# A change to a kernel

A Trainium2 kernel in raw Bass. Each change is traced through the code before it is run; then its result is given, and at the end why.

## The inputs

From the reference program:

~~~python
D_MODEL = 2048
BATCH = 1
SEQ = 256
DEPTH = 2
PLE_DIM = 256
ROPE_THETA = 10000.0
NORM_EPS = 1e-6
Q_BLOCK = 128
NEG = -1e30
FORCE = 1e6
GLA_HEADS = 8
GLA_DK = 64
GLA_DV = 128
GLA_GATE_RANK = 16
GLA_TAU = 16.0
GLA_CHUNK = 64
MLA_HEADS = 8
MLA_Q_RANK = 512
MLA_KV_RANK = 512
MLA_NOPE = 128
MLA_ROPE = 64
MLA_V = 128
NSA_HEADS = 16
NSA_KV_GROUPS = 4
NSA_HPG = NSA_HEADS // NSA_KV_GROUPS
NSA_HEAD_DIM = 128
NSA_CMP_LEN = 32
NSA_CMP_STRIDE = 16
NSA_SEL_LEN = 64
NSA_SEL_TOPK = 16
NSA_WINDOW = 512
NSA_SEL_QCHUNK = 32
FFN_HIDDEN = -(-8 * D_MODEL // (3 * 256)) * 256
AB_SPLITS = (GLA_HEADS * GLA_DK, GLA_HEADS * GLA_DK, GLA_HEADS * GLA_DV, GLA_HEADS * GLA_DV,
             GLA_GATE_RANK, MLA_Q_RANK, MLA_KV_RANK, MLA_ROPE)
AB_IN = sum(AB_SPLITS)
AB_MIX = GLA_HEADS * GLA_DV + MLA_HEADS * MLA_V
NSA_KV_W = NSA_KV_GROUPS * NSA_HEAD_DIM
NSA_SPLITS = (NSA_HEADS * NSA_HEAD_DIM,) + (NSA_KV_W,) * 6 + (3 * NSA_HEADS,)
NSA_IN = sum(NSA_SPLITS)
~~~

The reference program's inputs, by name, type and shape:

~~~text
x: float32 [1, 256, 2048]
p: float32 [2, 1, 256, 256]
positions: int32 [1, 256]
ln_mix_pre: float32 [2, 2048]
ln_mix_post: float32 [2, 2048]
ln_ffn_pre: float32 [2, 2048]
ln_ffn_post: float32 [2, 2048]
ab_w_in: float32 [1, 2048, 4176]
gla_w_alpha_up: float32 [1, 16, 512]
gla_b_alpha: float32 [1, 512]
gla_norm_w: float32 [1, 128]
mla_q_norm_w: float32 [1, 512]
mla_w_uq: float32 [1, 512, 1536]
mla_kv_norm_w: float32 [1, 512]
mla_w_ukv: float32 [1, 512, 2048]
ab_w_out: float32 [1, 2048, 2048]
nsa_w_in: float32 [1, 2048, 5168]
nsa_b_gate: float32 [1, 48]
nsa_cmp_pos: float32 [1, 2, 32, 128]
nsa_cmp_w1: float32 [1, 2, 4096, 128]
nsa_cmp_w2: float32 [1, 2, 128, 128]
nsa_w_out: float32 [1, 2048, 2048]
ffn_w_gate: float32 [2, 2048, 5632]
ffn_w_up: float32 [2, 2048, 5632]
ffn_w_down: float32 [2, 5632, 2048]
ple_w_gate: float32 [2, 2048, 2048]
ple_b_gate: float32 [2, 2048]
ple_w_proj: float32 [2, 256, 2048]
~~~

## The kernel

This version passes the check below. Parts that the changes do not touch are left out, as marked.

~~~python
from contextlib import ExitStack
import numpy as np
import concourse.bass as bass
from concourse import mybir
from concourse.alu_op_type import AluOpType as ALU
F32 = mybir.dt.float32
F32R = mybir.dt.float32r
U32 = mybir.dt.uint32
I32 = mybir.dt.int32
ACT = mybir.ActivationFunctionType
AX = mybir.AxisListType
P = 128
D = 2048
SEQ = 256
NT = SEQ // P
KC = D // P
FFN = 5632
PLE = 256
# ... lines 19 to 31 left out
ZC0, ZC1, ZC2, QG, UQN, UQR, UKK, UKV, KG, VG, GG, OUT0 = 0, 1, 2, 3, 4, 6, 7, 9, 11, 12, 14, 16
FFN0 = OUT0 + 6
GROUPS = (4, 4, 3)
FFN_SLOTS = sum(2 * n + 4 for n in GROUPS)
L1 = FFN0 + FFN_SLOTS + 6
SKC, SVC, SKS, SW1, SKW, SVS, SVW, SGT, SQ, OUT1 = (L1 + i for i in (0, 1, 2, 3, 4, 5, 6, 7, 8, 12))
FFN1 = OUT1 + 6
OUTS, FFNS = (OUT0, OUT1), (FFN0, FFN1)
# ... lines 40 to 45 left out
TQ = {}
_n = 0
for _name, _k in (("mix0", 8), ("cqkv", 4), ("gla", 4), ("p0", 1), ("ffn0", 8), ("hid0", 22), ("ple0", 8),
                  ("mix1", 8), ("p1", 1), ("ffn1", 8), ("hid1", 22), ("ple1", 8)):
    TQ[_name] = _n
# ... lines 51 to 54 left out
def ffn_base(layer, g):
    return FFNS[layer] + sum(2 * n + 4 for n in GROUPS[:g])
MLA_STEPS = 4
# ... lines 58 to 82 stand in the diff
    return 1 if UQN <= s < KG or any(s in p for p in PROJ) else 4
BASE = [0]
for _s in range(NSLOTS):
# ... lines 86 to 101 stand in the diff
    def loop(self, s):
        self.less = 4 * s - BASE[s]
    def __call__(self, s):
# ... lines 105 to 115 left out
        self.eng, self.sem, self.n, self.i, self.per, self.base = eng, sem, 0, None, 0, 0
# ... lines 117 to 126 left out
def build(nc, T):
# ... lines 128 to 131 left out
    nsa_in, nsa_out = rows(T["nsa_w_in"][0]), rows(T["nsa_w_out"][0])
# ... lines 133 to 139 left out
    with ctx:
# ... lines 141 to 146 left out
        def sem(name):
            return ctx.enter_context(nc.semaphore(name))
# ... lines 149 to 165 left out
        ss = sb("ss", [P, NT, 4])
# ... lines 167 to 169 left out
        rt = sb("rt", [P, 2, 512])
# ... lines 171 to 211 left out
        Fm, PJ = zt("Fm", 0, [P, NT, D]), zt("PJ", 16384, [P, NT, D])
        Eb, Hb = zt("Eb", 32768, [P, NT, 512]), zt("Hb", 36864, [P, NT, 512])
        wbc, pp = zt("wbc", 40960, [P, D]), zt("pp", 49152, [P, NT, PLE])
        PXh, PXl = zt("PXh", 51200, [P, 2, SEQ], F32R), zt("PXl", 53248, [P, 2, SEQ], F32R)
        XA, XB, PX = (XAh, XAl), (XBh, XBl), (PXh, PXl)
        XIN, XMID = (XA, XB), (XB, XA)
        PG = ctx.enter_context(nc.psum_tensor("PG", [P, 2, NT, 512], F32))
        MB = ctx.enter_context(nc.psum_tensor("MB", [P, 4, 512], F32))
# ... lines 220 to 225 left out
        evac_a, evac_v = sem("evac_a"), sem("evac_v")
# ... lines 227 to 232 left out
        sq_done = sem("sq_done")
        mul_done = sem("mul_done")
# ... lines 235 to 238 left out
        end_add, end_tanh = sem("end_add"), sem("end_tanh")
        zn_ok, kr_ok, qr_ok = sem("zn_ok"), sem("kr_ok"), sem("qr_ok")
# ... lines 241 to 246 stand in the diff
        ga_ps, ga_t, ga_n, ga_l, ga_ok = (sem(n) for n in ("ga_ps", "ga_t", "ga_n", "ga_l", "ga_ok"))
        gb_ps, ge_a, ge_v = sem("gb_ps"), sem("ge_a"), sem("ge_v")
# ... lines 249 to 269 left out
        def _(sp):
# ... lines 271 to 280 left out
            def unit(s, j, src, kc, ncol):
                if not (isinstance(s, int) and U(s) + j < 4):
                    sp.wait_ge(lo_ready, U(s) + (j - 3))
                place = U.place(s, j)
                dst = raw[:, place, 0:kc * ncol].rearrange("p (c n) -> p c n", c=kc)
                sp.dma_start(dst, src).then_inc(raw_in[place], 16)
            def k_units(s, w, col, ncol=512, kc=4, c0=0, wrap=KC):
                for j in range(4):
                    c = (c0 + j * kc) % wrap
                    unit(s, j, w[:, c:c + kc, bass.ds(col, ncol)], kc, ncol)
            for n, s in enumerate((ZC0, ZC1, ZC2)):
                for j in range(4):
                    if n == 0:
                        c = slice(512 * j, 512 * j + 512)
                        sp.dma_start(h[:, :, c], x_d[:, :, c]).then_inc(x_in[j], 16)
                    unit(s, j, ab_in[:, 4 * j:4 * j + 4, 3072 + W_ZC * n:3072 + W_ZC * n + W_ZC], 4, W_ZC)
                if n == 0:
                    for dst, src in start:
                        sp.dma_start(dst, src, allow_slow_non_contiguous=True).then_inc(start_in, 16)
                    for dst, src in late:
                        sp.dma_start(dst, src).then_inc(const_in, 16)
            k_units(QG, ab_in, 0)
            for n in range(7):
                src = uq[:, :, 512 * n:512 * n + 512] if n < 3 else ukv[:, :, 512 * (n - 3):512 * (n - 3) + 512]
                unit(UQN + n, 0, src, 4, 512)
            for n in range(5):
                k_units(KG + n, ab_in, 512 * (n + 1))
            for layer in range(2):
                if layer == 0:
                    for n in range(4):
                        k_units(OUTS[0] + n, ab_out, 512 * n, c0=8)
                else:
# ... lines 313 to 321 stand in the diff
                for g, n in enumerate(GROUPS):
                    b, p0 = ffn_base(layer, g), sum(GROUPS[:g])
                    with sp.Fori(0, n) as i:
                        k_units(i * 2 + b, wg[layer], i * 512 + 512 * p0)
                        k_units(i * 2 + (b + 1), wu[layer], i * 512 + 512 * p0)
                    with sp.Fori(0, 4) as i:
                        k_units(i + (b + 2 * n), wd[layer], i * 512, kc=n, c0=4 * p0, wrap=FFN)
                for i in (2, 3):
                    unit(PROJ[layer][i], 0, plp[layer][:, 0:2, 512 * i:512 * i + 512], 2, 512)
                U.loop(GATE[layer])
                with sp.Fori(0, 4) as i:
# ... lines 333 to 346 left out
            for i in range(3):
                sp.wait_ge(h_ok, 5 + i)
                sp.dma_start(out_d[:, :, 512 * i:512 * i + 512], h[:, :, 512 * i:512 * i + 512]).then_inc(out_st, 16)
            for m in range(NT):
                sp.wait_ge(h_ok, 8 + m)
                sp.dma_start(out_d[:, m, 1536:D], h[:, m, 1536:D]).then_inc(out_st, 16)
            sp.wait_ge(out_st, 80)
# ... lines 354 to 396 left out
        @block.tensor
        def _(pe):
# ... lines 399 to 408 stand in the diff
                            t = nc.tensor.transpose(MB[:, k, o:o + P], src(2 * b + c, m), ident[:, :])
                    t.then_inc(tx_ps, 1)
            def unit(s, j, X, kc=4, ncol=512, need=None, par=None, pos=None, banks=None, fine=False, mid=None, half=False):
                pe.wait_ge(hi_ready, U(s) + (j + 1))
                par = s % 2 if par is None else par
                pos = j if pos is None else pos
                bank = (lambda m: PG[:, par, m, 0:ncol]) if banks is None else banks
                k = U.place(s, j) % 2
                def product(x, w, c, m):
                    chunk = max(pos, 0) * kc + c
                    return mm(bank(m), X[x][:, chunk, m * P:(m + 1) * P], w[:, k, c * ncol:(c + 1) * ncol],
                              start=x == 0 and w is wh and c == 0 and pos in (0, -1),
                              stop=w is wl and c == kc - 1 and pos in (3, -1))
                for c in range(kc):
                    if need is not None and (c == 0 or fine and c == 2):
                        pe.wait_ge(tx_hi, need - 1 + c // 2 if fine else need)
                    for m in range(NT):
                        last = product(0, wh, c, m)
                if mid and mid[0] == 1:
                    mid[1]()
                if need is not None:
                    pe.wait_ge(tx_lo, need)
                if half:
                    pe.wait_ge(lo_ready, U(s) + (j + 1))
                    for m in range(NT):
                        for x, w in ((1, wh), (0, wl)):
                            for c in range(kc):
                                last = product(x, w, c, m)
                        if m == 0:
                            last.then_inc(half_done, 1)
                else:
                    for x, w in ((1, wh), (0, wl)):
                        if w is wl:
                            pe.wait_ge(lo_ready, U(s) + (j + 1))
                        for c in range(kc):
                            for m in range(NT):
                                last = product(x, w, c, m)
                        if x == 1 and mid and mid[0] == 2:
                            mid[1]()
                last.then_inc(unit_done, 1)
# ... lines 449 to 461 left out
            def banks_free(s):
                if isinstance(s, int) and s < 2:
                    return
                pe.wait_ge(evac_a, s - 1)
                pe.wait_ge(evac_v, s - 1)
            def mla_step(t):
                if t:
                    pe.wait_ge(att_v, t)
                if t > 1:
                    pe.wait_ge(pt_sb, min(t - 1, MLA_STEPS))
# ... lines 472 to 496 left out
            def nsa_step(t):
                if t == 0:
                    pe.wait_ge(kt_sb, 4)
                if 2 <= t:
                    g, j = (t - 2) // 4, (t - 2) % 4
                    pe.wait_ge(pt_sb, MLA_STEPS + t - 1)
# ... lines 503 to 512 left out
                if t in CP_STEP:
                    pe.wait_ge(cs_ok, CP_STEP[t] + 1)
# ... lines 515 to 518 left out
                if t < NSA_STEPS:
                    g, j = t // 4, t % 4
                    if t:
                        pe.wait_ge(mx_ok, MLA_STEPS + t)
# ... lines 523 to 530 left out
                if 1 <= t <= NSA_STEPS:
# ... lines 532 to 534 left out
                    pe.wait_ge(pct_sb, sum(c <= t for c in CP_STEP))
# ... lines 536 to 628 left out
            def gap(s, j):
# ... lines 630 to 635 left out
                if (s, j) == (UQR + 2, 0):
# ... lines 637 to 639 left out
                    pe.wait_ge(tx_lo, TQ["gla"])
# ... lines 641 to 645 left out
                if (s, j) in MLA_AT:
                    t = MLA_AT[(s, j)]
                    if t == 0:
                        pe.wait_ge(qrt_sb, 1)
                        pe.wait_ge(evac_a, UKK + 2)
                        pe.wait_ge(evac_v, UKK + 2)
                    if t == 2:
                        pe.wait_ge(evac_a, UKV + 2)
                        pe.wait_ge(evac_v, UKV + 2)
                    mla_step(t)
                if (s, j) in GLA_AT:
                    if GLA_AT[(s, j)] == 0:
                        pe.wait_ge(att_v, MLA_STEPS + 2)
                    gla_gap(GLA_AT[(s, j)])
                if (s, j) == (OUT0, 1):
                    pe.wait_ge(go_ok, 1)
                    transpose_in(lambda c, m: gg[:, m, c * P:(c + 1) * P], 4, TQ["gla"], 4)
# ... lines 663 to 669 stand in the diff
                    if k == 1:
                        pe.wait_ge(evac_a, SVC + 1)
                    if k:
# ... lines 673 to 675 left out
                if (s, j) == (SW1 + 1, 2):
                    pe.wait_ge(ge_ok, 1)
                    pe.wait_ge(tx_lo, TQ["p1"])
# ... lines 679 to 718 left out
            def crossing(pr, X, q, ready, need=None):
# ... lines 720 to 722 left out
                def ready_and_free(b, m):
                    if b in (2, 3):
                        pe.wait_ge(evac_a, pr + 1)
# ... lines 726 to 730 left out
            for s in range(1, OUT0):
                banks_free(s)
                for j in range(units(s)):
# ... lines 734 to 743 left out
                    if (s, j) == (QG, 3):
                        pe.wait_ge(tx_lo, TQ["gla"])
                    gap(s, j)
            for layer in range(2):
                s0 = OUTS[layer]
                if layer == 0:
                    banks_free(s0)
                    for j in range(4):
                        if j == 0:
                            pe.wait_ge(att_v, MLA_STEPS + 2)
                        if j >= 2:
                            pe.wait_ge(tx_lo, TQ["gla"] + 2 * j - 2)
                        unit(s0, j, XB)
                        gap(s0, j)
                else:
                    for n, (panel, part) in enumerate(OUT_UNITS):
                        if part == 0:
                            nsa_guard(OUT1 + panel)
                            banks_free(OUT1 + panel)
# ... lines 763 to 769 stand in the diff
                q = TQ[f"ffn{layer}"]
                crossing(PROJ[layer][0], XIN[layer], q, updated(20 * layer), need=q)
                U.loop(FFNS[layer])
                for g, n in enumerate(GROUPS):
                    b = ffn_base(layer, g)
                    q0 = TQ[f"hid{layer}"] + 2 * sum(GROUPS[:g])
                    def hid_in(p):
                        pe.wait_ge(evac_v, p * 2 + (b + 2))
# ... lines 778 to 842 left out
        def _(act):
# ... lines 844 to 848 left out
            def split(s, j, w=None):
                w = w or width(s)
                place = U.place(s, j)
                act.wait_ge(raw_in[place], U.landed(s, j))
# ... lines 853 to 862 stand in the diff
                        for c in range(2):
                            k = 2 * b + c
                            last = A(X[:, c0 + k, :], src[:, c * SEQ:(c + 1) * SEQ], ACT.Copy,
                                     scale=vcol[:, col + k:col + k + 1])
                        last.then_inc(tx_hi, 1)
            def fresh_slot(s, X, name, col=None, after=lambda j: None, first=0):
                for j in range(first, 4):
                    split(s, j)
                    split_in(X, 2, TQ[name], 0, col, 2 * j, 4)
                    after(j)
            def norm_sums(k):
# ... lines 874 to 879 left out
                for m in range(NT):
                    A(Fm[:, m, :], h[:, m, :], ACT.Square, accum_out=ss[:, m, 0:1]).then_inc(ssq, 1)
            def scaled(dst, src, k):
                A(dst, src, ACT.Copy, scale=rsd[:, k, 0:1]).then_inc(evac_a, 1)
# ... lines 884 to 903 left out
            def nsa_stage(t):
                if t >= 2:
                    act.wait_ge(pv_done, MLA_STEPS + t - 1)
                    A(XMID[1][0][:, t - 2, :], MB[:, 2, 0:SEQ], ACT.Copy).then_inc(o_hi, 1)
# ... lines 908 to 913 left out
                if 1 <= t <= NSA_STEPS:
                    act.wait_ge(pt_done, MLA_STEPS + t)
                    A(PT1[:, :, :], MB[:, 2:4, 0:384], ACT.Copy).then_inc(pt_sb, 1)
            def gla_stage(k):
# ... lines 918 to 923 left out
                if k == 1:
# ... lines 925 to 927 left out
                    A(rt[:, :, :], MB[:, 2:4, :], ACT.Exp).then_inc(ge_a, 1)
# ... lines 929 to 940 left out
            def evac(s):
                act.wait_ge(unit_done, U.end(s))
                src = PG[:, s % 2, 0, :]
                if s in (ZC0, ZC1, ZC2):
                    if s == ZC0:
                        act.wait_ge(pw_done, 1)
                    scaled(zc[:, 0, W_ZC * s:W_ZC * (s + 1)], src[:, 0:W_ZC], 0)
                elif s in (UQN, UQN + 1, UKK, UKK + 1):
                    t, c = (QnT, 4 * (s - UQN)) if s < UKK else (KnT, 4 * (s - UKK))
                    A(flat(t[:, c:c + 2, :]), src, ACT.Copy).then_inc(evac_a, 1)
                elif s in (GG, GG + 1):
                    act.wait_ge(ge_v, 1)
                    if s == GG + 1:
                        act.wait_ge(evac_v, GG + 1)
                    act.wait_ge(rs_ok, 1)
                    for m in range(NT):
                        last = A(rt[:, m, :], PG[:, s % 2, m, :], ACT.Tanh, scale=rsh[:, 0, m:m + 1])
                    last.then_inc(evac_a, 1)
                elif s in COPY0:
                    t, c = COPY0[s]
                    w = shape_of(s)[1]
                    if s in (UKV, UKV + 1):
                        A(t[:, 0, c:c + w], src[:, 0:w], ACT.Copy).then_inc(evac_a, 1)
                    else:
                        scaled(t[:, 0, c:c + w], src[:, 0:w], 0 if s < L1 else 2)
                elif s == SVC:
                    act.wait_ge(pw_done, POW.index("mix1") + 1)
                    scaled(KB[:, 1, 0, :], src, 2)
                elif s == SW1:
                    act.wait_ge(ge_x, 1)
                    A(GU[:, :, :], GU[:, :, :], ACT.Tanh, scale=GELU_C / 2).then_inc(ge_e, 1)
                    act.drain().then_inc(evac_a, 1)
                elif s == SGT:
                    act.wait_ge(evac_v, SGT + 1)
                    A(gates[:, :, :], gates[:, :, :], ACT.Tanh, scale=0.5).then_inc(gx_e, 1)
                    act.drain().then_inc(evac_a, 1)
                else:
                    act.drain().then_inc(evac_a, 1)
            def at_gap(k):
                if k == (QG, 2):
                    act.wait_ge(tx_ps, TQ["cqkv"] + 1)
# ... lines 982 to 995 left out
                if k == (OUT0, 1):
                    split_in(XBh, 4, TQ["gla"], 8, banks=4)
                    act.wait_ge(go_ok, 1)
# ... lines 999 to 1005 stand in the diff
                    A(flat((kcT, vcT, ksT, kwT)[n][:, :, :]), flat(MB[:, 2:4, :]), ACT.Copy).then_inc(kt_sb, 1)
                if k == (SW1 + 2, 2):
                    act.wait_ge(c2_ps, 1)
                    A(flat(KcT[:, :, :]), MB[:, 0, 0:P], ACT.Copy).then_inc(c2_a, 1)
                for op, g in NSA_AT.get(k, ()):
                    if op == "qt":
                        act.wait_ge(qt_ps, g + 1)
                        A(flat(QT[:, g % 2, :, :]), flat(PG[:, (SQ + g) % 2, :, :]), ACT.Copy).then_inc(qt_sb, 1)
                    if op == "cs":
                        act.wait_ge(cs_in, g + 1)
# ... lines 1016 to 1022 stand in the diff
            def stage(s, j):
                if j == evac_stage(s):
                    evac(s - 1)
                if (s, j) == (ZC1, 1):
                    act.wait_ge(ang_ok, 1)
                    A(sinT[:, :, :], ang[:, :, :], ACT.Sin)
                    A(cosT[:, :, :], kk[:, :, :], ACT.Sin).then_inc(trig_ok, 1)
                for k in STAGED_ACT.get((s, j), ()):
                    at_gap(k)
                if (s, j) in ((SKC + 1, 3), (SVC + 1, 3)):
                    n = s - SKC - 1
                    act.wait_ge(bt_ok, n + 1)
                    A(BL[:, n, :, 0, :], BT[:, :, :], ACT.Copy).then_inc(bh_ok, 1)
# ... lines 1036 to 1050 left out
            split_in(XAh, 2, TQ["mix0"], 0, 0, 0, 4)
# ... lines 1052 to 1054 left out
            for s in range(1, OUT0 + 1):
                for j in range(units(s)):
                    split(s, j)
                    stage(s, j)
            stage(OUT0, 4)
            for layer in range(2):
                s0 = OUTS[layer]
# ... lines 1062 to 1070 stand in the diff
                        for j in range(4):
                            split(i + (s0 + 1), j)
# ... lines 1073 to 1087 stand in the diff
                    src = PG[:, pr[i] % 2, :, :] if i % 2 else MB[:, 2:4, :]
                    A(PJ[:, :, i * 512:i * 512 + 512], src, ACT.Copy).then_inc(evac_a, 1)
                split(pr[0], 0, 1024)
                s = s0 + 3
                act.wait_ge(half_done, 2 * layer + 1)
                A(rt[:, 0, :], PG[:, s % 2, 0, :], ACT.Square, accum_out=ss[:, 0, 3:4]).then_inc(sq_done, 1)
                act.wait_ge(unit_done, U.end(s))
                A(rt[:, 1, :], PG[:, s % 2, 1, :], ACT.Square, accum_out=ss[:, 1, 3:4]).then_inc(evac_a, 1)
                split(pr[1], 0, 1024)
                act.wait_ge(evac_v, s + 1)
# ... lines 1098 to 1103 left out
                for g, n in enumerate(GROUPS):
                    b = ffn_base(layer, g)
                    q0 = TQ[f"hid{layer}"] + 2 * sum(GROUPS[:g])
                    def gate_tanh(s):
                        act.wait_ge(unit_done, U.end(s))
                        act.wait_ge(evac_v, s)
# ... lines 1110 to 1113 left out
                        last.then_inc(evac_a, 1)
                    def down_panel(i, g, d):
                        s = i + d
                        if g == 0:
                            act.wait_ge(unit_done, U.end(s))
                            A(Fm[:, 0, bass.ds(i * 512, 512)], PG[:, s % 2, 0, :], ACT.Copy).then_inc(evac_a, 1)
                            return
                        act.drain().then_inc(evac_a, 1)
                        if g == 2:
                            act.wait_ge(add_done, i + (4 * layer + 1))
                            A(rt[:, 0, :], Fm[:, 0, bass.ds(i * 512, 512)], ACT.Square,
                              scale=rsq[:, 1 + 2 * layer, 0:1], accum_out=ss[:, 0, bass.ds(i, 1)]).then_inc(sq_done, 1)
                            act.wait_ge(evac_v, s + 1)
                            A(rt[:, 1, :], Fm[:, 1, bass.ds(i * 512, 512)], ACT.Square,
                              scale=rsq[:, 1 + 2 * layer, 1:2], accum_out=ss[:, 1, bass.ds(i, 1)]).then_inc(sq_done, 1)
# ... lines 1129 to 1139 left out
                    with act.Fori(0, n - 1) as i:
# ... lines 1141 to 1143 left out
                        act.drain().then_inc(evac_a, 1)
# ... lines 1145 to 1156 left out
                    act.drain().then_inc(evac_a, 1)
# ... lines 1158 to 1166 left out
                def gate_panel(i):
                    act.wait_ge(evac_v, i + (gt0 + 1))
                    A(Eb[:, :, :], Eb[:, :, :], ACT.Tanh, scale=0.5).then_inc(evac_a, 1)
# ... lines 1170 to 1198 left out
                for i in range(4):
# ... lines 1200 to 1202 left out
                            gate_panel(i)
                    split_in(XIN[1][0], 2, TQ["mix1"], 0, 32, 2 * i, 4)
# ... lines 1205 to 1215 stand in the diff
            step = Steps(v, dve_step)
            U = Ring()
            def flat(t):
                return t.rearrange("p a t -> p (a t)")
            def split(s, j, w=None):
                v.wait_ge(hi_ready, U(s) + (j + 1))
                w = w or width(s)
                place = U.place(s, j)
# ... lines 1224 to 1233 stand in the diff
                                        ALU.subtract).then_inc(tx_lo, 1)
                    else:
                        for c in range(2):
                            k = 2 * b + c
                            last = V.scalar_tensor_tensor(
                                X[1][:, c0 + k, :], src[:, c * SEQ:(c + 1) * SEQ], vcol[:, col + k:col + k + 1],
                                X[0][:, c0 + k, :].bitcast(F32), ALU.mult, ALU.subtract)
                        last.then_inc(tx_lo, 1)
# ... lines 1242 to 1264 left out
            def scaled(dst, src, k):
                V.tensor_scalar(dst, src, rsd[:, k, 1:2], None, ALU.mult).then_inc(evac_v, 1)
# ... lines 1267 to 1278 left out
            def rope(src, dst, cos, sin, hd, done, par_sem):
                for m in range(NT):
                    n = 512 // (2 * hd)
                    a, b = (rt[:, k, :].rearrange("p (h x e) -> p h x e", x=2, e=hd) for k in range(2))
                    cs, sn = (t[:, m, ::64 // hd].rearrange("p (h x e) -> p h x e", h=1, x=1)
# ... lines 1284 to 1297 left out
            def softmax(t, SP, scale, gate=None, meanwhile=lambda: None):
                v.wait_ge(s_done, t + 1)
# ... lines 1300 to 1306 stand in the diff
                v.wait_ge(exp_ok, t + 1)
                step(V.reciprocal(sm[:, 8:12], sm[:, 4:8]))
# ... lines 1309 to 1326 left out
            def nsa_stage(t, meanwhile):
                if t >= 2:
                    v.wait_ge(o_hi, MLA_STEPS + t - 1)
# ... lines 1330 to 1335 left out
            def gla_stage(k):
# ... lines 1337 to 1343 left out
                if k == 1:
                    v.wait_ge(evac_a, KG + 1)
# ... lines 1346 to 1351 left out
                    V.tensor_tensor(kg[:, :, :], kg[:, :, :], rt[:, :, :], ALU.mult).then_inc(ge_v, 1)
# ... lines 1353 to 1391 left out
            def evac(s):
                v.wait_ge(unit_done, U.end(s))
                cur[0] = s
                par = s % 2
# ... lines 1396 to 1398 left out
                elif s in (UQN, UQN + 1, UKK, UKK + 1):
                    t, c = (QnT, 4 * (s - UQN)) if s < UKK else (KnT, 4 * (s - UKK))
                    V.tensor_copy(flat(t[:, c + 2:c + 4, :]), src).then_inc(evac_v, 1)
# ... lines 1402 to 1405 left out
                elif s in (GG, GG + 1):
                    v.wait_ge(evac_a, s + 1)
                    c = 512 * (s - GG)
                    V.scalar_tensor_tensor(gg[:, :, c:c + 512], rt[:, :, :], 1.0, PG[:, par, :, :],
                                           ALU.add, ALU.mult).then_inc(evac_v, 1)
                    v.wait_ge(evac_v, s + 1)
# ... lines 1412 to 1417 left out
                elif s in COPY0:
                    t, c = COPY0[s]
                    w = shape_of(s)[1]
                    if s in (UKV, UKV + 1):
                        V.tensor_copy(t[:, 1, c:c + w], src[:, 0:w]).then_inc(evac_v, 1)
                    else:
                        scaled(t[:, 1, c:c + w], src[:, 0:w], 0 if s < L1 else 2)
                elif s == SVC:
                    scaled(KB[:, 1, 1, :], src, 2)
                    v.wait_ge(evac_v, s + 1)
# ... lines 1428 to 1441 left out
                elif s == SW1:
                    step(V.tensor_copy(GU[:, :, :], PG[0:60, par, :, P:2 * P]))
                    V.tensor_tensor(GX[:, :, :], PG[0:60, par, :, 0:P], GU[:, :, :], ALU.add).then_inc(evac_v, 1)
                    v.wait_ge(evac_v, s + 1)
# ... lines 1446 to 1451 left out
                elif s == SGT:
# ... lines 1453 to 1457 left out
                    last.then_inc(evac_v, 1)
                    v.wait_ge(gx_e, 1)
                    step(V.tensor_scalar(gates[:, :, :], gates[:, :, :], 1.0, 0.5, ALU.add, ALU.mult))
            def lowrank_sums(k):
                for m in range(NT):
                    x = zc[:, m, 16 + 512 * k:528 + 512 * k]
                    step(V.tensor_tensor_reduce(out=rt[:, 0, :], in0=x, in1=x, scale=1.0, scalar=0.0,
                                                op0=ALU.mult, op1=ALU.add,
                                                accum_out=pwi[:, 2 * k + m:2 * k + m + 1]))
# ... lines 1467 to 1473 left out
            def rope_kr():
                v.wait_ge(trig_ok, 1)
                for m in range(NT):
                    x = zc[:, m, 1040:1104].rearrange("p (x e) -> p x e", x=2)
                    a, b = (rt[:, k, 0:64].rearrange("p (x e) -> p x e", x=2) for k in range(2))
                    cs, sn = (t[:, m, ::2].rearrange("p (x e) -> p x e", x=1).broadcast_to([P, 2, 32])
# ... lines 1480 to 1489 left out
            def compressed(g):
# ... lines 1491 to 1498 left out
                col = lambda k: cst[:, k, :].rearrange("p (a n) -> p a n", n=1).broadcast_to([P, 8, 16])
                step(V.tensor_reduce(cst[:, 0, :], c8, AX.X, ALU.max))
                V.tensor_tensor(c8, c8, col(0), ALU.subtract).then_inc(cs_in, 1)
# ... lines 1502 to 1532 left out
            def at_gap(k):
                if k == (QG, 2):
                    split_in(XB, 4, TQ["cqkv"], 0, 64)
                if k in MLA_AT:
                    mla_stage(MLA_AT[k])
                if k in GLA_AT:
                    gla_stage(GLA_AT[k])
# ... lines 1540 to 1546 stand in the diff
                        last = V.tensor_copy(GE[:, kv, :, 0:NCMP], MB[:, 0, 64 * kv:64 * kv + 60].rearrange(
                            "p (g n) -> p g n", g=4))
                    last.then_inc(gl_ok, 1)
# ... lines 1550 to 1556 left out
                for op, g in NSA_AT.get(k, ()):
                    if op == "cs":
                        compressed(g)
                    if op == "st":
# ... lines 1561 to 1567 stand in the diff
                    angles()
                    norm_ready(0)
                if (s, j) == (SKC + 1, 0):
                    norm_stats(2)
                    norm_ready(2)
                    for m in range(NT):
                        for t in (cosT, sinT):
                            last = V.tensor_scalar(t[:, m, :], t[:, m, :], rsd[:, 2, m:m + 1], None, ALU.mult)
                    step(last)
                if (s, j) == (ZC2, 2):
                    v.wait_ge(evac_a, ZC1 + 1)
                    lowrank_sums(0)
                if (s, j) == (QG, 1):
                    v.wait_ge(evac_a, ZC2 + 1)
                    lowrank_sums(1)
                    V.tensor_scalar(pwi[:, 0:4], pwi[:, 0:4], 1.0 / 512, EPS, ALU.mult, ALU.add).then_inc(pw_req, 1)
                if (s, j) == (QG, 2):
                    lowrank_scale()
                if (s, j) == (QG, 3):
                    rope_kr()
                if (s, j) == (OUT0, 1):
# ... lines 1589 to 1594 stand in the diff
                    if n:
                        v.wait_ge(bh_ok, 1)
                    src = (kcT, vcT)[n][:, :, :].rearrange("p g (n l) -> p l g n", l=16)
                    for a in range(2):
                        c = 32 * n + 16 * a
                        pos = posT[:, c:c + 16].rearrange("p (l g n) -> p l g n", g=1, n=1).broadcast_to([P, 16, 4, 15])
                        last = V.tensor_tensor(BT[:, 16 * a:16 * a + 16, :].rearrange("p l (g n) -> p l g n", g=4),
                                               src[:, :, :, a:a + 15], pos, ALU.add)
                    last.then_inc(bt_ok, 1)
                    v.wait_ge(bh_ok, n + 1)
                    v.wait_ge(bt_ok, n + 1)
                    V.tensor_tensor(BL[:, n, :, 1, :], BT[:, :, :], BL[:, n, :, 0, :].bitcast(F32),
                                    ALU.subtract).then_inc(bl_ok, 1)
# ... lines 1608 to 1610 left out
            for j in range(1, 4):
                split(0, j)
                split_in(XA, 2, TQ["mix0"], 0, 0, 2 * j, 4)
            for s in range(1, OUT0 + 1):
                for j in range(units(s)):
                    split(s, j)
                    stage(s, j)
            stage(OUT0, 4)
            for layer in range(2):
                s0 = OUTS[layer]
                def mixer_panel(i, done=None):
                    s = i + s0
# ... lines 1623 to 1631 stand in the diff
                        for j in range(4):
                            split(i + (s0 + 1), j)
# ... lines 1634 to 1646 stand in the diff
                    V.tensor_tensor(Fm[:, 1, 1536:D], PG[:, s % 2, 1, :], wbc[:, 1536:D], ALU.mult).then_inc(evac_v, 1)
                    split(pr[1], 0, 1024)
                    v.wait_ge(evac_v, s + 1)
                    v.sem_inc(evac_v, 2)
                split(pr[0], 0, 1024)
                v.wait_ge(half_done, 2 * layer + 1)
                v.wait_ge(sq_done, 12 * layer + 4)
                V.tensor_tensor(Fm[:, 0, 1536:D], PG[:, s % 2, 0, :], wbc[:, 1536:D], ALU.mult).then_inc(mul_done, 1)
                v.wait_ge(mul_done, 4 * layer + 4)
                v.wait_ge(evac_a, s + 1)
# ... lines 1657 to 1661 left out
                for g, n in enumerate(GROUPS):
                    b = ffn_base(layer, g)
                    q0 = TQ[f"hid{layer}"] + 2 * sum(GROUPS[:g])
                    def silu(s):
                        v.wait_ge(evac_a, s + 1)
                        V.scalar_tensor_tensor(Eb[:, :, :], Eb[:, :, :], 1.0, PG[:, b % 2, :, :],
                                               ALU.add, ALU.mult).then_inc(evac_v, 1)
                    def hidden(s):
                        v.wait_ge(unit_done, U.end(s))
                        v.wait_ge(evac_v, s)
                        V.tensor_tensor(Hb[:, :, :], Eb[:, :, :], PG[:, (b + 1) % 2, :, :],
                                        ALU.mult).then_inc(evac_v, 1)
                    def down_panel(i, g, d):
# ... lines 1675 to 1677 left out
                        if g == 0:
                            V.tensor_copy(Fm[:, 1, c], PG[:, s % 2, 1, :]).then_inc(evac_v, 1)
# ... lines 1680 to 1683 left out
                        V.tensor_tensor(Fm[:, 1, c], PG[:, s % 2, 1, :], Fm[:, 1, c], ALU.add).then_inc(evac_v, 1)
                    def weigh(i):
                        c = bass.ds(i * 512, 512)
                        v.wait_ge(wbc_in, 16 * (3 * layer + 2))
                        for m in range(NT):
                            v.wait_ge(sq_done, i * 2 + (12 * layer + 5 + m))
# ... lines 1690 to 1740 left out
                def gate_add(i):
# ... lines 1742 to 1746 left out
                    V.tensor_tensor(Eb[:, 1, :], PG[:, s % 2, 1, :], wbc[:, c], ALU.add).then_inc(evac_v, 1)
                def gate_mul(i):
                    s, c = i + gt0, bass.ds(i * 512, 512)
                    v.wait_ge(evac_a, s + 1)
# ... lines 1751 to 1762 left out
                V.tensor_tensor(Fm[:, 0, c], PG[:, s % 2, 0, :], Fm[:, 0, c], ALU.add).then_inc(add_done, 1)
                v.wait_ge(unit_done, U.end(s))
                V.tensor_tensor(Fm[:, 1, c], PG[:, s % 2, 1, :], Fm[:, 1, c], ALU.add).then_inc(evac_v, 1)
                v.wait_ge(evac_v, s + 1)
                v.sem_inc(evac_v, 2)
                v.wait_ge(sq_done, 12 * layer + 12)
# ... lines 1769 to 1773 left out
                if layer == 1:
# ... lines 1775 to 1784 left out
                    def end_in(m):
                        V.tensor_tensor(Eb[:, m, :], PG[:, s % 2, m, :], wbc[:, c], ALU.add).then_inc(end_add, 1)
# ... lines 1787 to 1801 left out
                for i in range(4):
                    for j in range(4):
                        if j == 1:
                            gate_add(i)
                        split(gt0 + 1 + i, j)
# ... lines 1807 to 1817 stand in the diff
    nc = bacc.Bacc("TRN2", target_bir_lowering=False, num_devices=1, dynamic_dma_scratch_size=1024)
    arrays, tensors = {}, {}
# ... lines 1820 to 1835 left out
~~~

## The check

Each version is built for the chip and then run in the instruction-level simulator with its race detector on. The run must end, and the outputs must be finite and agree with the reference within bounds. A version can fail by a data race, a semaphore race, a deadlock, NaN or inf, wrong values, a read of memory that it has not written, or a refusal by the build. The simulator fills memory that was never written with NaN and refuses most reads of bytes that still belong to an earlier tile. The race detector takes semaphore waits and drains, with what follows from them, as order. Queue order serves between TensorE's matmuls and transposes, except in the row-tile case below; on another engine it does not order a compute instruction's write after an earlier compute instruction's read, whatever the distance. It also counts as data races, when nothing orders them, two engines on one PSUM bank and 32-partition quadrant, reads included; two matmuls from different row tiles of one tiling mode into one bank and quadrant; and two Pool instructions in which different Q7 cores both read or both write the same 16 partitions, the cores being counted from each operand's start partition. A wait on an engine's compute instruction covers its earlier compute instructions. Most reads of SBUF or PSUM bytes last written under another tensor's name are refused, padding included.

## Change 1, to the kernel above

~~~diff
--- before.py
+++ after.py
@@ -58,25 +58,19 @@
 NSA_STEPS = 16
 MLA_AT = {(UKV + 2, 1): 0, (UKV + 2, 3): 1, (UKV + 3, 1): 2, (UKV + 3, 3): 3, (UKV + 4, 1): 4, (UKV + 4, 3): 5}
 def nsa_plan():
-    plan, t = {}, 0
-    for g in range(3):
-        for j in range(4):
-            ops = [("qt", g)] if j == 1 else [("cs", g)] if j == 2 else []
-            if (g, j) >= (0, 3):
-                ops.append(("st", t))
-                t += 1
-            plan[(SQ + 1 + g, j)] = ops
-    plan[(SQ + 3, 3)] += [("st", t)]
-    plan[(OUT1, 0)] = [("qt", 3), ("st", t + 1)]
-    plan[(OUT1, 1)] = [("cs", 3), ("st", t + 2)]
-    for k, gap in enumerate(((OUT1, 2), (OUT1, 3), (OUT1, 3), (OUT1 + 1, 0), (OUT1 + 1, 1), (OUT1 + 1, 1))):
-        plan.setdefault(gap, []).append(("st", t + 3 + k))
-    assert t + 3 + k == NSA_STEPS + 1
+    plan = {}
+    for g in range(4):
+        plan[(SQ + 1 + g, 1) if g < 3 else (OUT1, 0)] = [("qt", g)]
+        plan[(SQ + 1 + g, 2) if g < 3 else (OUT1, 1)] = [("cs", g)]
+    gaps = [(s, j) for s in range(SQ + 1, OUT1 + 2) for j in range(4)][2:]
+    assert len(gaps) == NSA_STEPS + 2
+    for t, gap in enumerate(gaps):
+        plan.setdefault(gap, []).append(("st", t))
     return plan
 NSA_AT = nsa_plan()
-PP_AT = {(OUT0, 2): 0, (OUT1 + 1, 2): 1}
-OUT_UNITS = ((0, 0), (0, 1), (1, 0), (1, 1), (0, 2), (1, 2), (0, 3), (1, 3))
-CP_STEP = {0: 0, 4: 1, 8: 2, 12: 3}
+PP_AT = {(OUT0, 2): 0, (OUT1 + 2, 2): 1}
+OUT_UNITS = ((0, 0), (0, 1), (1, 0), (1, 1), (0, 2), (1, 2), (2, 0), (2, 1), (2, 2), (0, 3), (1, 3), (2, 3))
+CP_STEP = {1: 0, 5: 1, 9: 2, 13: 3}
 GLA_AT = {(GG, 1): 0, (GG, 2): 1, (GG, 3): 2, (GG + 1, 0): 3, (GG + 1, 1): 4, (GG + 1, 2): 5}
 KT_AT = {(SKC + 1, 1): 0, (SVC + 1, 1): 1, (SKS + 1, 1): 2, (SKW + 1, 1): 3}
 def units(s):
@@ -86,16 +80,16 @@
     BASE.append(BASE[-1] + units(_s))
 def staged(prompt):
     plan = {}
-    for slots in (range(QG, OUT0 + 1), range(L1, OUT1 + 2)):
+    for slots in (range(QG, OUT0 + 1), range(L1, OUT1 + 3)):
         run = [(s, j) for s in slots for j in range(units(s))]
         for x, gap in enumerate(run):
             at = x + (1 if gap[0] in prompt else 2)
             plan.setdefault(run[at] if at < len(run) else (slots[-1], 4), []).append(gap)
     return plan
 STAGED_ACT = staged((QG, GG, GG + 1, OUT0))
-STAGED_DVE = staged((QG, GG, GG + 1, OUT0) + tuple(range(SQ + 1, OUT1 + 2)))
+STAGED_DVE = staged((QG, GG, GG + 1, OUT0) + tuple(range(SQ + 1, OUT1 + 3)))
 def evac_stage(s):
-    return None if s in (0, L1, OUT1 + 1) else 0 if QG < s <= KG else 1
+    return None if s in (0, L1, OUT1 + 1, OUT1 + 2) else 0 if QG < s <= KG else 1
 class Ring:
     def __init__(self):
         self.less = 0
@@ -241,6 +235,7 @@
         al_ps, al_sb = sem("al_ps"), sem("al_sb")
         qrt_ps, kz_ok, qrt_sb = sem("qrt_ps"), sem("kz_ok"), sem("qrt_sb")
         s_done, pt_done, pv_done = sem("s_done"), sem("pt_done"), sem("pv_done")
+        s_read = sem("s_read")
         mx_ok, exp_ok, o_hi = sem("mx_ok"), sem("exp_ok"), sem("o_hi")
         pt_sb = sem("pt_sb")
         att_v, p_ok, head_ok = sem("att_v"), sem("p_ok"), sem("head_ok")
@@ -313,9 +308,7 @@
                     for n, (panel, part) in enumerate(OUT_UNITS):
                         unit(OUT1 + n // 4, n % 4,
                              nsa_out[:, 4 * part:4 * part + 4, 512 * panel:512 * panel + 512], 4, 512)
-                    U.loop(OUT1)
-                    with sp.Fori(0, 2) as i:
-                        k_units(i + (OUT1 + 2), nsa_out, i * 512 + 1024)
+                    k_units(OUT1 + 3, nsa_out, 1536)
                 for i in range(2):
                     unit(PROJ[layer][i], 0, plp[layer][:, 0:2, 512 * i:512 * i + 512], 2, 512)
                 U.loop(FFNS[layer])
@@ -399,10 +392,10 @@
             mm = nc.tensor.matmul
             pstep = Steps(pe, pe_step)
             U = Ring()
-            def transpose_in(src, n, q, banks=2):
+            def transpose_in(src, n, q, banks=2, bank0=0):
                 for b in range(n):
                     pe.wait_ge(tx_lo, q + (b - 1 if banks == 2 else 0))
-                    k = b % banks
+                    k = bank0 + b % banks
                     for c in range(2):
                         for m in range(NT):
                             o = c * SEQ + m * P
@@ -663,7 +656,7 @@
                 if (s, j) in PP_AT:
                     layer = PP_AT[(s, j)]
                     pe.wait_ge(pp_in, 16 * layer + 16)
-                    transpose_in(lambda c, m: pp[:, m, c * P:(c + 1) * P], 1, TQ[f"p{layer}"])
+                    transpose_in(lambda c, m: pp[:, m, c * P:(c + 1) * P], 1, TQ[f"p{layer}"], bank0=3 * layer)
                 if (s, j) in KT_AT:
                     k = KT_AT[(s, j)]
                     pe.wait_ge(ke_ok, k + 1)
@@ -763,7 +756,7 @@
                         pe.wait_ge(head_ok, 4 * part + 4)
                         unit(OUT1 + n // 4, n % 4, XMID[1], par=(OUT1 + panel) % 2, pos=part)
                         gap(OUT1 + n // 4, n % 4)
-                for s in range(s0 + 1 + layer, s0 + 4):
+                for s in range(s0 + 1 + 2 * layer, s0 + 4):
                     banks_free(s)
                     for j in range(4):
                         unit(s, j, XMID[layer], half=(s, j) == (s0 + 3, 3))
@@ -853,10 +846,10 @@
                 if not (isinstance(s, int) and U(s) + j < 2):
                     act.wait_ge(unit_done, U(s) + (j - 1))
                 A(wh[:, place % 2, 0:w], raw[:, place, 0:w], ACT.Copy).then_inc(hi_ready, 1)
-            def split_in(X, n, q, c0, col=None, b0=0, banks=2):
+            def split_in(X, n, q, c0, col=None, b0=0, banks=2, bank0=0):
                 for b in range(b0, b0 + n):
                     act.wait_ge(tx_ps, q + (b + 1))
-                    src = MB[:, b % banks, :]
+                    src = MB[:, bank0 + b % banks, :]
                     if col is None:
                         A(flat(X[:, bass.ds(c0 + 2 * b, 2), :]), src, ACT.Copy).then_inc(tx_hi, 1)
                     else:
@@ -999,7 +992,7 @@
                     act.dma_start(wbc[:, :], T["ln_mix_post"][0:1, :].broadcast_to([P, D])).then_inc(wbc_in, 16)
                     act.dma_start(pp[:, :, :], p_d[0]).then_inc(pp_in, 16)
                 if k in PP_AT:
-                    split_in(PXh, 1, TQ[f"p{PP_AT[k]}"], 0)
+                    split_in(PXh, 1, TQ[f"p{PP_AT[k]}"], 0, bank0=3 * PP_AT[k])
                 if k in KT_AT:
                     n = KT_AT[k]
                     act.wait_ge(kt_ps, n + 1)
@@ -1016,7 +1009,7 @@
                         A(csc[:, :, :, :], csc[:, :, :, :], ACT.Exp).then_inc(cs_e, 1)
                     if op == "st":
                         nsa_stage(g)
-                if k == (OUT1 + 1, 1):
+                if k == (OUT1 + 1, 3):
                     act.wait_ge(head_ok, NSA_STEPS)
                     act.dma_start(wbc[:, :], T["ln_mix_post"][1:2, :].broadcast_to([P, D])).then_inc(wbc_in, 16)
                     act.dma_start(pp[:, :, :], p_d[1]).then_inc(pp_in, 16)
@@ -1062,9 +1055,10 @@
                 def mixer_panel(i, done=None):
                     s = i + s0
                     act.wait_ge(unit_done, done or U.end(s))
-                    A(rt[:, 0, :], PG[:, s % 2, 0, :], ACT.Square, accum_out=ss[:, 0, bass.ds(i, 1)]).then_inc(sq_done, 1)
+                    src = MB if layer and i == 2 else PG[:, s % 2, :, :]
+                    A(rt[:, 0, :], src[:, 0, :], ACT.Square, accum_out=ss[:, 0, bass.ds(i, 1)]).then_inc(sq_done, 1)
                     act.wait_ge(mul_done, i + (4 * layer + 1))
-                    A(rt[:, 1, :], PG[:, s % 2, 1, :], ACT.Square, accum_out=ss[:, 1, bass.ds(i, 1)]).then_inc(evac_a, 1)
+                    A(rt[:, 1, :], src[:, 1, :], ACT.Square, accum_out=ss[:, 1, bass.ds(i, 1)]).then_inc(evac_a, 1)
                 U.loop(s0)
                 if layer == 0:
                     with act.Fori(0, 3) as i:
@@ -1073,15 +1067,12 @@
                             if j == 1:
                                 mixer_panel(i)
                 else:
-                    for s in (OUT1 + 2, OUT1 + 3):
-                        for j in range(4):
-                            split(s, j)
-                            if (s, j) == (OUT1 + 2, 0):
-                                mixer_panel(0, U(OUT1 + 1) + 3)
-                            if (s, j) == (OUT1 + 2, 1):
-                                act.wait_ge(evac_a, OUT1 + 1)
-                            if j == 1:
-                                mixer_panel(s - OUT1 - 1)
+                    mixer_panel(0, U(OUT1 + 2) + 2)
+                    for j in range(4):
+                        split(OUT1 + 3, j)
+                        if j < 2:
+                            act.wait_ge(evac_a, OUT1 + 1 + j)
+                            mixer_panel(1 + j, U(OUT1 + 2) + 3 + j)
                 pr, f0 = PROJ[layer], FFNS[layer]
                 def proj_panel(i):
                     act.wait_ge(unit_done, U.end(pr[i]))
@@ -1205,11 +1196,11 @@
                     last = square_panel(i)
                     if i < 3:
                         step(last)
-                for s in range(L1 + 1, OUT1 + 2):
+                for s in range(L1 + 1, OUT1 + 3):
                     for j in range(units(s)):
                         split(s, j)
                         stage(s, j)
-                stage(OUT1 + 1, 4)
+                stage(OUT1 + 2, 4)
         @block.vector
         def _(v):
             V = nc.vector
@@ -1224,10 +1215,10 @@
                 k = place % 2
                 V.tensor_tensor(wl[:, k, 0:w], raw[:, place, 0:w], wh[:, k, 0:w].bitcast(F32),
                                 ALU.subtract).then_inc(lo_ready, 1)
-            def split_in(X, n, q, c0, col=None, b0=0, banks=2):
+            def split_in(X, n, q, c0, col=None, b0=0, banks=2, bank0=0):
                 for b in range(b0, b0 + n):
                     v.wait_ge(tx_hi, q + (b + 1))
-                    src = MB[:, b % banks, :]
+                    src = MB[:, bank0 + b % banks, :]
                     if col is None:
                         c = bass.ds(c0 + 2 * b, 2)
                         V.tensor_tensor(flat(X[1][:, c, :]), src, flat(X[0][:, c, :]).bitcast(F32),
@@ -1300,7 +1291,8 @@
                 for b in range(2):
                     last = V.scalar_tensor_tensor(SP[:, b, :], MB[:, b, 0:384], scale, flat(cmask[:, :, :]),
                                                   ALU.mult, ALU.add)
-                step(last)
+                last.then_inc(s_read, 1)
+                v.wait_ge(s_read, t + 1)
                 V.tensor_reduce(sm[:, 0:2], SP[:, :, 0:P], AX.X, ALU.max, negate=True)
                 V.tensor_reduce(sm[:, 2:4], SP[:, :, P:384], AX.X, ALU.max, negate=True).then_inc(mx_ok, 1)
                 meanwhile()
@@ -1540,7 +1532,7 @@
                 if k == (OUT0, 1):
                     split_in(XB, 4, TQ["gla"], 8, banks=4)
                 if k in PP_AT:
-                    split_in(PX, 1, TQ[f"p{PP_AT[k]}"], 0)
+                    split_in(PX, 1, TQ[f"p{PP_AT[k]}"], 0, bank0=3 * PP_AT[k])
                 if k == (SW1 + 1, 2):
                     v.wait_ge(gl_ps, 1)
                     for kv in range(2):
@@ -1561,7 +1553,7 @@
                         x = 4 * k[0] + k[1] + 2
                         nsa_stage(g, lambda: split_once(x // 4, x % 4))
             def stage(s, j):
-                if j == evac_stage(s):
+                if j == evac_stage(s) and s != OUT1:
                     evac(s - 1)
                 if (s, j) == (ZC1, 0):
                     norm_stats(0)
@@ -1589,6 +1581,8 @@
                     gla_out()
                 for k in STAGED_DVE.get((s, j), ()):
                     at_gap(k)
+                if (s, j) == (OUT1, 0):
+                    evac(s - 1)
                 if (s, j) in ((SKC + 1, 3), (SVC + 1, 3)):
                     n = s - SKC - 1
                     v.wait_ge(kt_sb, n + 1)
@@ -1623,9 +1617,10 @@
                     v.wait_ge(unit_done, done or U.end(s))
                     v.wait_ge(wbc_in, 16 * (3 * layer + 1))
                     c = bass.ds(i * 512, 512)
-                    V.tensor_tensor(Fm[:, 1, c], PG[:, s % 2, 1, :], wbc[:, c], ALU.mult).then_inc(mul_done, 1)
+                    src = MB if layer and i == 2 else PG[:, s % 2, :, :]
+                    V.tensor_tensor(Fm[:, 1, c], src[:, 1, :], wbc[:, c], ALU.mult).then_inc(mul_done, 1)
                     v.wait_ge(sq_done, i + (12 * layer + 1))
-                    V.tensor_tensor(Fm[:, 0, c], PG[:, s % 2, 0, :], wbc[:, c], ALU.mult).then_inc(evac_v, 1)
+                    V.tensor_tensor(Fm[:, 0, c], src[:, 0, :], wbc[:, c], ALU.mult).then_inc(evac_v, 1)
                 U.loop(s0)
                 if layer == 0:
                     with v.Fori(0, 3) as i:
@@ -1634,13 +1629,11 @@
                             if j == 1:
                                 mixer_panel(i)
                 else:
-                    for s in (OUT1 + 2, OUT1 + 3):
-                        for j in range(4):
-                            split(s, j)
-                            if (s, j) == (OUT1 + 2, 0):
-                                mixer_panel(0, U(OUT1 + 1) + 3)
-                            if j == 1:
-                                mixer_panel(s - OUT1 - 1)
+                    mixer_panel(0, U(OUT1 + 2) + 2)
+                    for j in range(4):
+                        split(OUT1 + 3, j)
+                        if j < 2:
+                            mixer_panel(1 + j, U(OUT1 + 2) + 3 + j)
                 pr, f0 = PROJ[layer], FFNS[layer]
                 s = s0 + 3
                 def last_rows():
@@ -1807,11 +1800,11 @@
                         if j == 1:
                             gate_mul(i)
                     split_in(XIN[1], 2, TQ["mix1"], 0, 32, 2 * i, 4)
-                for s in range(L1 + 1, OUT1 + 2):
+                for s in range(L1 + 1, OUT1 + 3):
                     for j in range(units(s)):
                         split_once(s, j)
                         stage(s, j)
-                stage(OUT1 + 1, 4)
+                stage(OUT1 + 2, 4)
 def kernel(**inputs):
     import concourse.bacc as bacc
     from concourse.bass_utils import run_bass_kernel_spmd
~~~

### Trace

1. The diff, in order.
- `nsa_plan`: attention steps move to one per gap over (SQ+1,2)..(OUT1+1,3). `PP_AT` moves to (OUT1+2,2), `OUT_UNITS` grows from 8 to 12 entries with panel 2 in it, and `CP_STEP` shifts by one.
- `staged`, `evac_stage`: the range is extended to OUT1+2, and both OUT1+1 and OUT1+2 have no staged evacuation.
- New semaphore `s_read`.
- sp: 12 units from `OUT_UNITS`, then `k_units(OUT1 + 3, nsa_out, 1536)`.
- PE, ACT, DVE: `bank0` argument; the layer 1 `pp` transpose uses MB bank 3.
- PE: the plain panel loop starts at `s0 + 1 + 2 * layer`.
- ACT, DVE `mixer_panel`: panel 2 of layer 1 reads MB banks 0 and 1; panel 0 waits for `U(OUT1 + 2) + 2`.
- ACT: the `wbc`/`pp` DMA moves to gap (OUT1+1,3).
- DVE `softmax`: `step(last)` becomes an increment and wait on `s_read`; `evac(OUT1-1)` moves after the staged gaps.
- The stage loops end at OUT1+2.

2. Plan count. Slots SQ+1..OUT1+1 are 5 (OUT1 = SQ+4), giving 20 gaps, less 2 = 18 = `NSA_STEPS + 2`. First: st 0 at (SQ+1,2), after cs 0 in the same list. Middle: st 9 at (OUT1-1,3), st 10 at (OUT1,0). Last: st 17 at (OUT1+1,3). PE step 1 now asks `cs_ok` 1 one gap after cs 0, which DVE serves as prompt gap (SQ+1,2) at stage (SQ+1,3). The assertion holds.

3. `s_read`: does the wait match the number of increments? `softmax` runs once per t, with `s_done, t + 1` as its entry wait. Each call adds 1 and waits for t+1, so t=0 waits 1 and t=19 waits 20. The wait covers both writes of `SP` before the reduces read it. The same-engine read after write is ordered by that semaphore.

4. DMA units and places. `OUT_UNITS` has 12 entries, so n//4 runs 0..2 and fills OUT1, OUT1+1, OUT1+2 completely; `k_units(OUT1 + 3, ..., 1536)` is the fourth. The PE loop for layer 1 is `range(OUT1+3, OUT1+4)`, one slot. Unit totals agree: 16 on both sides. With u = U(OUT1): U(OUT1+1) = u+4, U(OUT1+2) = u+8.

5. Head availability. At n=0 PE asks `head_ok` 4, at n=1 8, at n=4 (part 2) 12, at n=9 (part 3) 16. Head t-2 completes in stage t. St 9 precedes unit n=1 and gives 8 heads; st 13 at gap (OUT1,3) precedes n=4 and gives 12; st 17 at gap (OUT1+1,3) precedes n=8, so 16 heads exist before n=9. DVE serves gap (OUT1,3) at stage (OUT1+1,0), reached after its split of unit 4, which needs no unit from n=4 on. These waits are satisfiable.

6. Where does PE put panel 2? The unit line is untouched: `unit(OUT1 + n // 4, n % 4, XMID[1], par=(OUT1 + panel) % 2, pos=part)`. It passes no `banks`, so panel 2 goes to `PG[:, OUT1 % 2]`, the same banks as panel 0. Yet `mixer_panel(2)` reads `src = MB`. Entry n=6 is (2,0), whose `pos` 0 has `start=True`, while panel 0 still lacks part 3 (n=9). On values alone, panels 0 and 2 would both be wrong: the Trainium skill's PSUM page says a `first_mm` matmul clears the bank's written bits and overwrites. Whether PE gets that far is the next question.

7. What precedes n=6? The line `if part == 0:` leads to `nsa_guard(OUT1 + panel)` and `banks_free(OUT1 + panel)`, also unchanged. The body of `nsa_guard` is left out and is not relied on. `banks_free` runs:
- n=0: evac_a, evac_v >= OUT1-1.
- n=2: both >= OUT1.
- n=6: s = OUT1+2, both >= OUT1+1.
In the old list panel 2 was outside these interleaved units.

8. Who brings `evac_a` to OUT1 and OUT1+1? ACT `stage(OUT1, 1)` calls `evac(OUT1-1)`, giving OUT1. That needs only split (OUT1,1), whose wait is `unit_done` u+0, so n=2 is served. `evac_stage` is None for OUT1+1 and OUT1+2, so `evac(OUT1)` never runs. The next value comes from the second Square in `mixer_panel(0, U(OUT1 + 2) + 2)`; the line `act.wait_ge(evac_a, OUT1 + 1 + j)` at j=0 confirms that this call brings the count to OUT1+1. Its entry is `act.wait_ge(unit_done, u+10)`.

9. Can unit_done reach u+10? With PE held before n=6, units 0..5 are done and unit_done = u+6. ACT split waits for `U(s) + (j - 1)`: unit 7 needs u+6 and passes, unit 8 at (OUT1+2,0) needs u+7 and stops. So ACT stops even before `stage(OUT1 + 2, 4)` and `mixer_panel(0)`. PE waits for ACT's increment, ACT waits for PE's seventh unit. The cycle is closed.

10. Does DVE offer another way out? `evac(OUT1-1)`, now after the gaps in `stage(OUT1, 0)`, gives evac_v = OUT1. The next increment for a panel is in `mixer_panel(0, U(OUT1 + 2) + 2)` with the same u+10 wait. So `evac_v >= OUT1+1` is also unreachable. Increments inside omitted gap code cannot be excluded by sight, but the counts s+1 per slot in the printed waits leave no surplus.

11. Moved DVE evacuation: `evac(OUT1-1)` needs units of OUT1-1, and gap (OUT1-1,3) is served before it. PE step 9 in that gap lies ahead of n=0, whose `banks_free(OUT1)` asks OUT1-1 only. No earlier block follows.

12. The bank 3 transpose at (OUT1+2,2) and the moved `wbc`/`pp` loads: gap (OUT1+2,2) lies after n=10 and is never reached. The DMA is issued by ACT after `head_ok` 16, also beyond the block for the staged ACT gap.

13. Weighing: the stop at n=6 holds on every schedule, since PE needs panel 0 evacuated while panel 0's evacuation needs n=9. The mismatch of PG and MB lies behind it and would matter only if PE passed. No printed line shows a race before it. The forecast is a hang in the layer 1 output projection.

Verdict before the run: it deadlocks (chance of passing: 2 in 100).

### Result

The version deadlocked.

~~~text
DeadlockException: Deadlock detected!
simulate(): machine quiescent with 18 timeline(s) still parked — deadlock:
  core 0 I-1268: parked on SemWait { wait: SyncWait { sync_type: semaphore, id: 123, ant_name: Some("pw_req"), wait_mode: sem_ge_imm, wait_value: Some(8), wait_reg: None }, receive_overhead_ns: 35 }
  core 0 I-12946: parked on SemWait { wait: SyncWait { sync_type: semaphore, id: 116, ant_name: Some("unit_done"), wait_mode: sem_ge_imm, wait_value: Some(270), wait_reg: None }, receive_overhead_ns: 8 }
  core 0 I-15526: parked on SemWait { wait: SyncWait { sync_type: semaphore, id: 158, ant_name: Some("o_hi"), wait_mode: sem_ge_imm, wait_value: Some(19), wait_reg: None }, receive_overhead_ns: 7 }
[cut]
~~~

## Trying a fix

Steps 8 and 9 found it; step 6 found the unchanged PG destination. `unit_done` 270 is U(OUT1) + 7, ACT's split of unit 8, and `o_hi` 19 is DVE's step 16. PE's own line is cut. Panel 2 must skip the PG guards, wait for `s_read` and write MB.

~~~diff
--- before.py
+++ after.py
@@ -751,9 +751,12 @@
                 else:
                     for n, (panel, part) in enumerate(OUT_UNITS):
-                        if part == 0:
+                        if part == 0 and panel < 2:
                             nsa_guard(OUT1 + panel)
                             banks_free(OUT1 + panel)
+                        if part == 0 and panel == 2:
+                            pe.wait_ge(s_read, MLA_STEPS + NSA_STEPS)
                         pe.wait_ge(head_ok, 4 * part + 4)
-                        unit(OUT1 + n // 4, n % 4, XMID[1], par=(OUT1 + panel) % 2, pos=part)
+                        unit(OUT1 + n // 4, n % 4, XMID[1], par=(OUT1 + panel) % 2, pos=part,
+                             banks=(lambda m: MB[:, m, :]) if panel == 2 else None)
                         gap(OUT1 + n // 4, n % 4)
                 for s in range(s0 + 1 + 2 * layer, s0 + 4):
~~~

The last scores are issued at step 15, after unit n=5, and DVE reads them without needing n=6, so `s_read` reaches 20 and PE goes on to panel 2 in MB banks 0 and 1. Panel 0 can then finish at n=9, and `mixer_panel(2)` reads the banks that were written. The risk is a left-out step using MB bank 0 or 1 after step 15, or a later bank reuse with too weak a wait; the printed lines show neither. Chance of passing: 85 in 100.

The patched version passed the check.

The run confirms that the changed lines of the one hunk together let the program end with values in bounds; the patched version was not run on a chip. It cures the fault and keeps panel 2 among the interleaved units, so no part of the change is given up. Leaving out `nsa_guard` for panel 2 rests on a left-out body, and no run tested the guard, the `s_read` wait or the `banks` argument alone.

## Why change 1 failed

The deciding rule comes from the code: a wait must not depend on a later instruction of its own queue. In the passing kernel `OUT_UNITS` held only panels 0 and 1. Panel 2 came after panel 0's last part, n=6, when `mixer_panel(0, U(OUT1 + 1) + 3)` could run.

A chip would hang too: the Trainium skill's page on debugging hangs lists unsatisfiable semaphore waits as a cause.

The trace in hindsight. Steps 7 to 9 decided it, and they hold: the wait at n=6, the u+10 entry of `mixer_panel(0, ...)`, and "unit 8 at (OUT1+2,0) needs u+7 and stops". The trace set `nsa_guard` aside because its body is left out. Step 10's "leave no surplus" rested partly on left-out gap code; the result supports it. The second fault, panel 2 written to PG while `mixer_panel` reads MB, is real in the code, but no run reached it; the patched version lacks it, since it passes MB as `banks`.

To carry over. When a tile of work is added to an interleaved unit list, check every guard in that loop for the new entry: a wait for a bank's evacuation must not need a unit that the same queue issues later, and the bank written must be the one the readers were moved to.
